# A change to a kernel

A Trainium2 kernel in Tile. Each change is traced through the code before it is run; then its result is given, and at the end why.

## The inputs

From the reference program:

~~~python
D_MODEL = 1024
BATCH = 1
SEQ = 512
DEPTH = 1
CHUNK = 64
D_MIX = D_MODEL
D_MLSTM = D_MIX // 2
N_MLSTM_HEADS = 4
DH_MLSTM = D_MLSTM // N_MLSTM_HEADS
CONV_W = 4
D_GMLP = D_MIX - D_MLSTM
N_GMLP_GROUPS = 8
DG_GMLP = D_GMLP // N_GMLP_GROUPS
GMLP_BLOCK = 128
D_IN = 4 * D_MLSTM + 2 * N_MLSTM_HEADS + 2 * D_GMLP
N_EXPERT_GROUPS = 4
EXPERTS_PER_GROUP = 8
N_EXPERTS = N_EXPERT_GROUPS * EXPERTS_PER_GROUP
TOP_K = 2
D_FF_EXPERT = 512
MOE_BLOCK = 128
EPS = 1e-6
DEPTH_2 = 2
N_MIXERS = 2
N_HGRN_LAYERS = (DEPTH_2 + 1) // 2
N_ATTN_LAYERS = DEPTH_2 // 2
HGRN_EXPAND = 128
HGRN_HEADS = D_MODEL // HGRN_EXPAND
HGRN_KEY_DIM = HGRN_EXPAND
HGRN_VAL_DIM = D_MODEL // HGRN_HEADS
HGRN_QK_WIDTH = HGRN_HEADS * HGRN_KEY_DIM
HGRN_V_WIDTH = HGRN_HEADS * HGRN_VAL_DIM
HGRN_IN_WIDTH = 2 * HGRN_QK_WIDTH + 2 * HGRN_V_WIDTH
HGRN_CHUNK = 64
ATTN_HEAD_DIM = 128
DILATED_GROUPS = ((128, 1), (512, 4), (2048, 16))
HEADS_PER_GROUP = 4
N_GROUPS = len(DILATED_GROUPS)
def setup_inputs(seed=0):
    out = dict(first_inputs(seed))
    for name, value in second_inputs(seed + 1).items():
        if name != "x":
            out[name + "_2"] = value
    return out
def setup_inputs(seed=0):
    import zlib
    import numpy as np
    out = dict(_drawn_inputs(seed))
    spreads = {}
    factors = {'b_igate': 64.0,
     'g_gmlp_v': 128.384,
     'b_spatial': 200.0,
     'b_router_group': 3.001,
     'b_router_expert': 3.042,
     'norm_mix_2': 3.174,
     'norm_ffn_2': 3.084,
     'hgrn_lb_logits_2': 2.816,
     'hgrn_out_norm_2': 4.092,
     'final_norm_2': 7.119}
    for name, (base, spread) in spreads.items():
        noise = np.random.default_rng([zlib.crc32(name.encode()), seed]).standard_normal(out[name].shape)
        drawn = base * np.exp(spread * noise) if base else spread * noise
        out[name] = __import__('jax').numpy.asarray(drawn.astype(out[name].dtype))
    for name, factor in factors.items():
        out[name] = (out[name] * factor).astype(out[name].dtype)
    return out
~~~

## The kernel

This version passes the check below. Parts that the changes do not touch are left out, as marked.

~~~python
from contextlib import ExitStack
import math
import numpy as np
import concourse.bass as bass
import concourse.tile as tile
from concourse import mybir
import concourse._compat as _compat
def _warn_once_fixed(msg, *args, **kwargs):
    pass
_compat.warn_once_per_call_stack = _warn_once_fixed
_compat.log.warn_once_per_call_stack = _warn_once_fixed
FT = mybir.dt.float32
FR = mybir.dt.float32r
BF = mybir.dt.bfloat16
I32 = mybir.dt.int32
AF = mybir.ActivationFunctionType
OP = mybir.AluOpType
AX = mybir.AxisListType
ET = mybir.EngineType
PSUM = bass.MemoryType.PSUM
EPS = 1e-6
MAGIC = float(0x5F3759DF)
def unit_list(ws):
    return [(w, u) for w in ws for u in range(2)]
class Kern:
    def __init__(s, tc, a):
        s.tc, s.nc, s.a = tc, tc.nc, a
        s.slot = 0
    def after(s, later, earlier):
        s.tc.add_manual_dep(later.ins, earlier.ins.name,
                            mybir.DependencyInfo(mybir.DependencyClass.NoSync, mybir.DependencyReason.DATA),
                            reason="issue order")
    def rsqrt(s, ss, scale, n, out=None, pool=None):
        v, sm = s.nc.vector, pool or s.small
        m = sm.tile([128, n], FT, name=f"rs_m{n}")
        v.tensor_scalar(m, ss, scale, EPS, op0=OP.mult, op1=OP.add)
        if out is None:
            y = sm.tile([128, n], FT, name=f"rs_y{n}")
# ... lines 39 to 42 left out
        t = sm.tile([128, n], FT, name=f"rs_t{n}")
# ... lines 44 to 50 left out
        return y
    def evac_split(s, H, L, src, g=None, eng=None, then=None):
        eng = eng or s.nc.vector
        if g is None:
# ... lines 55 to 64 left out
    def wload(s, src, parts=None, w=None):
# ... lines 66 to 70 left out
        if tag is None:
            w = []
            for i, nm in enumerate(("wH", "wL")):
                t = s.whl.tile([128, 1024], FR, name=nm)
# ... lines 75 to 77 left out
        else:
            pool, tag = tag
            w = pool.tile([128, 2048], FT, name="raw", tag=tag, bufs=1)
# ... lines 81 to 90 left out
    def wgain(s, src):
        pool, tag = s.slots[s.slot % len(s.slots)]
        s.slot += 1
        w = pool.tile([128, 2048], FT, name="raw", tag=tag, bufs=1)
        return s.row_bcast(w[:, 0:1024], src, 1024)
    def part(s, w, k):
        if isinstance(w, list):
            w, k = w[k // 2], k % 2
        return w[:, k * 512:(k + 1) * 512]
    def wsplit(s, w, u, g=None, eng=None, then=None):
        with s.tc.high_priority(offset=s.ahead):
            H = s.whl.tile([128, 1024], FR, name="wH", bufs=s.wbufs)
            L = s.whl.tile([128, 1024], FR, name="wL", bufs=s.wbufs)
            if g is None:
                s.evac_split(H, L, w[:, u * 1024:(u + 1) * 1024], None, eng)
            else:
                for k in range(2):
                    s.evac_split(H[:, k * 512:(k + 1) * 512], L[:, k * 512:(k + 1) * 512],
                                 w[:, u * 1024 + k * 512:u * 1024 + (k + 1) * 512], g[:, k:k + 1], eng, then)
        return H, L
    def split_x(s):
        H = s.xp.tile([128, 8, 512], FR, name="xH")
        L = s.xp.tile([128, 8, 512], FR, name="xL")
        return H, L
    def transpose_rows(s, h, i, x, halves=(0, 4)):
        nc = s.nc
        for k in halves:
            ps = s.ps.tile([128, 4, 128], FT, name="aux")
            for kk in range(4):
                nc.tensor.transpose(ps[:, kk, :], h[:, i, (k + kk) * 128:(k + kk + 1) * 128], s.ident)
            sl = (slice(None), slice(k, k + 4), slice(i * 128, (i + 1) * 128))
            r = s.evac_split(x[0][sl], x[1][sl], ps)
        return r
    def row_scales(s, h, rc, i, c=None, then=None, halves=False):
        nc = s.nc
        c = i if c is None else c
        sq = s.junk.tile([128, 1024], BF, name="junk")
        ss = s.small.tile([128, 1], FT, name="ss")
        if halves:
            s2 = s.small.tile([128, 1], FT, name="ss")
# ... lines 131 to 139 left out
    def finish(s, h, pool, gain, out):
        nc = s.nc
        split = (0, 0, 1024, 512)
        def scale(i):
            o = pool.tile([128, 1024], FT, name="o", bufs=4)
            r = s.small.tile([128, 1], FT, name="r1")
            c = split[i]
            if c:
                nc.gpsimd.tensor_mul(o[:, :c], h[:, i, :c], gain[:, :c])
            return o, r, s.row_scales(h, r, i, 0, halves=i == 3)
        def store(i, o, r, then=None):
            c, rows = split[i], slice(i * 128, (i + 1) * 128)
            if c:
                t = nc.scalar.activation(o[:, :c], o[:, :c], AF.Copy, scale=r)
                if then:
                    s.after(t, then)
                (nc.scalar if i == 3 else nc.sync).dma_start(out[rows, :c], o[:, :c])
            if c < 1024:
                nc.vector.scalar_tensor_tensor(o[:, c:], h[:, i, c:], r, gain[:, c:], op0=OP.mult, op1=OP.mult)
                nc.sync.dma_start(out[rows, c:], o[:, c:])
# ... lines 160 to 162 left out
        o3, r3, then = scale(3)
        store(2, o2, r2, then)
        store(3, o3, r3)
    def spread(s, rc, pool, then=None):
        ps = s.ps.tile([128, 4, 128], FT, name="aux")
        for i in range(4):
            t = s.nc.tensor.transpose(ps[:, i], rc[:, i:i + 1].to_broadcast([128, 128]), s.ident)
            if then:
                s.after(t, then)
        rb = pool.tile([128, 512], FT, name="rb")
        s.nc.scalar.copy(rb, ps.rearrange("p a b -> p (a b)"))
        return rb
    def norm_x(s, h):
        x = s.split_x()
        rc = s.small.tile([128, 4], FT, name="rc", bufs=2)
        with s.tc.high_priority(offset=400):
            for i in range(4):
                s.transpose_rows(h, i, x)
        for i in range(4):
            s.row_scales(h, rc, i)
        return x, rc
    def col(s, pool, src, n, name):
        t = pool.tile([128, n], FT, name=name)
        s.nc.scalar.dma_start(t, src)
        return t
    def dense(s, units, act, token_major, ks=None, blocks=False, g=None, order=None, pre=None):
        nc = s.nc
        out = []
        for _ in range(4):
            o = s.pm.tile([128, 512], FT, name="mm")
# ... lines 193 to 195 left out
        W = dict(pre or {})
        def split(ui):
            if ui not in W:
                w, u = units[ui]
                W[ui] = s.wsplit(w, u, None if g is None else g[:, 2 * ui:2 * ui + 2])
            return W[ui]
        seen = [0] * 4
        s.mms = []
        for k, j in order or [(k, j) for k in range(n) for j in range(4)]:
            H, L = split(k // 2)
# ... lines 206 to 220 left out
    def add_h(s, h, i, n, o, rc=None):
        hs = h[:, i, n * 512:(n + 1) * 512]
        with s.tc.high_priority(offset=s.evac):
            if rc is None:
                s.added = s.nc.vector.tensor_add(hs, o, hs)
            else:
                s.added = s.nc.vector.scalar_tensor_tensor(hs, o, rc[:, i:i + 1], hs, op0=OP.mult, op1=OP.add)
    def out_rows(s, h, w, act, k0=0, rc=None):
        nc = s.nc
        W = [s.wsplit(w, n) for n in range(2)]
        aH, aL = act
        for i in range(4):
            js = slice(i * 128, (i + 1) * 128)
            for n in range(2):
                o = s.pm.tile([128, 512], FT, name="mm")
                H, L = W[n]
# ... lines 237 to 241 left out
    def out_tiles(s, h, ws, act, rc=None):
        W = [[s.wsplit(w, u) for u in range(2)] for w in ws]
        aH, aL = act
        for i in range(4):
            js = slice(i * 128, (i + 1) * 128)
            for n in range(2):
                o = s.pm.tile([128, 512], FT, name="mm")
                for k in range(4):
                    H, L = W[n][k // 2]
# ... lines 251 to 254 left out
    def out_half(s, h, n, w, act, ks, rc=None, tiles=False):
        order = [(k, i) for i in range(4) for k in range(4)] if tiles else None
        o = s.dense(unit_list([w]), act, True, ks=ks, order=order)
        for i in range(4):
            s.add_h(h, i, n, o[i], rc)
    def row_bcast(s, t, src, n):
        s.nc.scalar.dma_start(t, bass.AP(tensor=src.tensor, offset=src.offset, ap=[[0, 128], [1, n]]))
        return t
    def bcast(s, pool, src, n, tag="big", bufs=3):
        t = pool.tile([128, n], FT, name="bc", tag=tag, bufs=bufs)
        return s.row_bcast(t, src, n)
def mixer(s, h, later):
# ... lines 267 to 276 left out
    rc = s.small.tile([128, 4], FT, name="rc", bufs=2)
# ... lines 278 to 281 left out
    cv = cst.tile([128, 8, 4], FT, name="cv")
    nc.scalar.dma_start(cv, a["conv"])
    wif = s.wk.tile([128, 8, 128], FT, name="wif", tag="big", bufs=2)
    nc.scalar.dma_start(wif, a["w_if"])
    bif = cst.tile([4, 2], FT, name="bif")
    nc.scalar.dma_start(bif, a["b_if"])
    gv = s.bcast(cst, a["g_gmlp_v"], 512, "gv", 1)
    gy = cst.tile([128, 8], FT, name="gy")
    nc.scalar.dma_start(gy, a["g_y"])
    bs = cst.tile([128, 8], FT, name="bs")
    nc.scalar.dma_start(bs, a["b_sp"])
    wsp = cst.tile([128, 8, 128], FT, name="wsp")
    nc.scalar.dma_start(wsp, a["w_sp"])
    sel = cst.tile([36, 4, 128], FR, name="sel")
# ... lines 296 to 298 left out
    va = cst.tile([128, 4, 4, 130], FT, name="va")
# ... lines 300 to 305 left out
    qk = cst.tile([128, 8, 512], FT, name="qk")
    xp = s.wk.tile([128, 2, 515], FT, name="xpad", tag="big", bufs=2)
    v.memset(xp[:, :, 0:3], 0.0)
    for c in range(2):
        o = s.dense(unit_list([s.wload(a["w_in"][2 * c + 2 + i]) for i in range(2)]), x, False, g=g1)
        for j in range(4):
# ... lines 312 to 314 left out
            acc = s.wk.tile([128, 512], FT, name="t2")
# ... lines 316 to 320 left out
    wH = s.whl.tile([128, 8, 128], FR, name="wH")
    wL = s.whl.tile([128, 8, 128], FR, name="wL")
    for k in range(8):
        s.evac_split(wH[:, k], wL[:, k], wif[:, k], g1[:, k:k + 1])
    gp = s.pm.tile([128, 512], FT, name="mm")
# ... lines 326 to 328 left out
    ir = cst.tile([4, 512], FT, name="ir")
    lf = cst.tile([4, 512], FT, name="lf")
# ... lines 331 to 333 left out
    so = cst.tile([128, 4, 512], FT, name="so")
# ... lines 335 to 337 left out
    ab = s.wk.tile([4, 512], FT, name="row")
    v.tensor_scalar(ab, lf, 0.0, None, op0=OP.min)
    t = s.wk.tile([4, 512], FT, name="row")
# ... lines 341 to 344 left out
    M = cst.tile([4, 512], FT, name="M")
    v.tensor_tensor_scan(M, lf, ir, 0.0, op0=OP.add, op1=OP.max)
    ones = s.wk.tile([4, 512], FT, name="row")
    v.memset(ones, 1.0)
    rowA, colB = [], cst.tile([128, 4, 4], FT, name="colB")
    pc = s.ps.tile([128, 8, 4], FT, name="aux")
    for J in range(4):
        n = 512 - 128 * J
        r = s.wk.tile([4, 512], FT, name="rowA", tag="row")[:, :n]
        v.tensor_tensor_scan(r, ones[:, :n], lf[:, 128 * J:], 0.0, op0=OP.mult, op1=OP.add)
        cb = s.wk.tile([4, 128], FT, name="cb")
        v.tensor_sub(cb, ir[:, 128 * J:128 * J + 128], r[:, 0:128])
        v.tensor_sub(r, r, M[:, 128 * J:])
        rs = cst.tile([36, n], FR, name=f"rowA{J}")
# ... lines 359 to 364 left out
    eM = cst.tile([128, 4, 4], FT, name="eM")
    nc.scalar.activation(eM, pc[:, 4:8], AF.Exp, scale=-1.0)
    z = so.rearrange("p i (h d) -> p i h d", h=4)
    nq = cst.tile([128, 4, 4], FT, name="nq")
    for hd in range(4):
        PT = []
        for J in range(4):
            n = 512 - 128 * J
            S = s.ps.tile([128, 512], FT, name="aux")
            nc.tensor.matmul(S[:, :n], qk[:, 4 + hd, 128 * J:128 * J + 128], qk[:, hd, 128 * J:], start=True, stop=True)
            R = s.ps.tile([128, 512], FT, name="aux")
            nc.tensor.matmul(R[:, :n], sel[:, hd], rowA[J], start=True, stop=True)
            E = s.wk.tile([128, 512], FT, name="t2")
# ... lines 378 to 380 left out
            pt = s.wk.tile([128, n], FT, name=f"pt{J}")
            v.scalar_tensor_tensor(pt, S[:, :n], 128.0 ** -0.5, E[:, :n], op0=OP.mult, op1=OP.mult)
            PT.append(pt)
        for I0 in (0, 2):
            N = s.ps.tile([128, 2, 130], FT, name="aux")
# ... lines 386 to 391 left out
    vg = cst.tile([128, 4, 512], FT, name="vg")
    o = s.dense(unit_list([s.wload(a["w_in"][8 + i]) for i in range(2)]), x, True, g=g1)
    vss = cst.tile([128, 4], FT, name="vss")
    for i in range(4):
        nc.scalar.activation(vg[:, i], o[i], AF.Gelu_apprx_tanh, scale=rc[:, i:i + 1])
        sq = s.wk.tile([128, 512], FT, name="t2")
# ... lines 398 to 401 left out
    u = cst.tile([128, 4, 512], FT, name="u")
# ... lines 403 to 405 left out
    aq = cst.tile([128, 4, 4], FT, name="aq")
# ... lines 407 to 410 left out
    zss = cst.tile([128, 4, 4], FT, name="zss")
    zz = so
    for i in range(4):
        sq = s.wk.tile([128, 512], FT, name="t2")
# ... lines 415 to 422 left out
    for g in range(8):
        gs = slice(g * 64, (g + 1) * 64)
        mx = s.ps.tile([128, 4, 64], FT, name="aux")
        nc.tensor.matmul(mx, wsp[:, g], vg[:, :, gs], start=True, stop=True)
        v.scalar_tensor_tensor(u[:, :, gs], mx, bs[:, g:g + 1], u[:, :, gs], op0=OP.add, op1=OP.mult)
    gss = cst.tile([128, 4, 8], FT, name="gss")
    for i in range(4):
        sq = s.wk.tile([128, 512], FT, name="t2")
# ... lines 431 to 436 left out
    def y_T(src, k0):
        for e in range(4):
            ps = s.ps.tile([128, 512], FT, name="aux")
            for i in range(4):
                nc.tensor.transpose(ps[:, i * 128:(i + 1) * 128], src[:, i, e * 128:(e + 1) * 128], s.ident)
            s.evac_split(yT[0][:, k0 + e], yT[1][:, k0 + e], ps, gy[:, k0 + e:k0 + e + 1])
    def out_part(k0):
        for n in range(2):
            s.out_half(h, n, s.wload(a["w_out"][(k0 // 4) * 2 + n]), yT, [k0, k0 + 1, k0 + 2, k0 + 3], tiles=(k0 == 4 and n == 1))
# ... lines 446 to 453 left out
    def half(cols):
        return c(w[:, cols].reshape(2, 4, 128, 512).transpose(0, 2, 1, 3).reshape(2, 128, 2048))
# ... lines 456 to 476 left out
NE, CAP, NB = 32, 64, 16
TWICE = 22
def moe_tables(s):
    nc, a, v, rt = s.nc, s.a, s.nc.vector, s.rt
    g2 = s.col(rt, a["norm2_g"], 8, "g2")
    wr = rt.tile([128, 8, 36], FT, name="wr")
    nc.scalar.dma_start(wr, a["w_rt"])
    brt = rt.tile([128, 36], FT, name="brt")
    nc.scalar.dma_start(brt, bass.AP(tensor=a["b_rt"].tensor, offset=a["b_rt"].offset, ap=[[0, 128], [1, 36]]))
    tab = rt.tile([128, 3, 128], FT, name="tab")
    nc.scalar.dma_start(tab, a["moe_tab"])
    io = rt.tile([128, 512], FT, name="io")
    nc.scalar.dma_start(io, a["iota512"])
    order = rt.tile([128, 2, 128], BF, name="order")
    starts = rt.tile([128, 32], BF, name="starts")
# ... lines 492 to 500 left out
def moe(s, h, tables, early):
    nc, a, tc = s.nc, s.a, s.tc
    v = nc.vector
    mo, wk, late, sd = s.mo, s.wk, s.late, s.sd
    g2, wr, brt, tab, io, order, starts = tables
# ... lines 506 to 508 left out
    def T(name, *shape, p=128, dt=FT):
        t = mo.tile([p, *shape], dt, name=name)
        return t
    rc = s.small.tile([128, 4], FT, name="rc", bufs=2)
    def logits(i):
        xt = late.tile([128, 8, 128], FT, name="xg", bufs=2)
        for k in (0, 4):
            ps = s.ps.tile([128, 4, 128], FT, name="aux")
# ... lines 517 to 522 left out
        lt = s.pm.tile([36, 128], FT, name="dn", bufs=4)
        for k in range(8):
            nc.tensor.matmul(lt, wr[:, k], xt[:, k], start=(k == 0), stop=(k == 7))
        lc = wk.tile([36, 128], FT, name="lc", bufs=2)
        nc.scalar.copy(lc, lt)
        pl = s.pm.tile([128, 36], FT, name="gu", bufs=2)
# ... lines 529 to 532 left out
    A = T("A", 4, 32, dt=BF)
    E = T("E", 2, 4, 32)
# ... lines 535 to 538 left out
        def maximum(x, powers, m, e, f):
            v.tensor_reduce(m[:, c], x, axis=AX.X, op=OP.max)
            v.scalar_tensor_tensor(e, x, m[:, c], powers, op0=OP.is_equal, op1=OP.mult, accum_out=sm[:, f, c])
        def first(out, e, f, op):
            v.tensor_scalar(out, e, 2.0, sm[:, f, c], op0=OP.mult, op1=op)
# ... lines 544 to 556 left out
    eg, pg, d, q = T("eg", 4, 4), T("pg", 4), T("d", 4), T("q", 4)
    def weigh(i, then):
        c = slice(i, i + 1)
        s.after(v.tensor_sub(eg[:, i], gl[:, i], gm[:, c].to_broadcast([128, 4])), then)
        nc.scalar.activation(eg[:, i], eg[:, i], AF.Exp, accum_out=pg[:, c])
        v.tensor_sub(d[:, c], m2[:, c], m1[:, c])
        nc.scalar.activation(d[:, c], d[:, c], AF.Exp)
        nc.scalar.copy(sd[:, i, 0:1], rc[:, c])
        first = T("first", 32)
        v.scalar_tensor_tensor(first, E[:, 0, i], 1.0, eid, op0=OP.mult, op1=OP.mult, accum_out=sd[:, i, 2:3])
        v.scalar_tensor_tensor(q[:, c], d[:, c], 1.0, pg[:, c], op0=OP.add, op1=OP.mult)
        v.reciprocal(q[:, c], q[:, c])
        v.tensor_mul(sd[:, i, 4:5], q[:, c], d[:, c])
        v.tensor_sub(sd[:, i, 3:4], q[:, c], sd[:, i, 4:5])
    rank = T("rank", 5, 32)
    slot, sq = T("slot", 2, 4), T("sq", 5, 2, 4)
    xs = [T(f"xs{i}", 1024) for i in range(2)]
    for x in xs:
        nc.gpsimd.memset(x, 0.0)
    def onehots():
        return wk.tile([128, 4, 128], FT, name="oh", bufs=1)
    oh = onehots()
    def place(i):
        p = s.pm.tile([128, 2, 32], FT, name="dn", bufs=4)
# ... lines 581 to 588 left out
        for e in range(2):
            r = v.scalar_tensor_tensor(oh[:, i, 64 * e:64 * e + 64], io[:, 0:64], rank[:, i, e:e + 1],
                                       A[:, i, e:e + 1].to_broadcast([128, 64]), op0=OP.is_equal, op1=OP.mult)
        return r
    def side_of(oh):
        ps = s.pm.tile([128, 16], FT, name="dn", bufs=4)
        for i in range(4):
            nc.tensor.matmul(ps, oh[:, i], sd[:, i], start=(i == 0), stop=(i == 3))
        k = wk.tile([128, 16], FT, name="kept", bufs=3)
        nc.scalar.copy(k, ps)
        return k
    def at_slots(sl, cols, n):
        oh = onehots()
        for i in range(4):
            for j in range(0, 128, n):
                o = oh[:, i, j:j + n]
                v.tensor_scalar(o, cols, sl[:, 0, i:i + 1], None, op0=OP.is_equal)
                v.scalar_tensor_tensor(o, cols, sl[:, 1, i:i + 1], o, op0=OP.is_equal, op1=OP.add)
        return oh
    def prepare(p):
        side = side_of(at_slots(sq[:, p // 4], io[:, 128 * (p % 4):128 * (p % 4) + 128], 128))
        at = wk.tile([128, 1], I32, name="at", bufs=2)
        v.tensor_scalar(at, side[:, 5:6], 1024.0, None, op0=OP.add)
        nc.gpsimd.indirect_dma_start(xs[p % 2], None, s.rows, bass.IndirectOffsetOnAxis(ap=at, axis=0),
                                     bounds_check=511, oob_is_err=False)
        return side
    def warm(n):
        pw = s.pm.tile([128, 512], FT, name="dn", bufs=4)
        for i in range(n):
            nc.tensor.matmul(pw, s.ident, io, start=True, stop=True)
    for i in range(4):
        nc.scalar.dma_start(s.rows[i * 128:(i + 1) * 128], h[:, i])
        with tc.high_priority(offset=(400, 400, 0, 400)[i]):
# ... lines 622 to 627 left out
    def first_pair():
        xg = late.tile([128, 8, 128], FT, name="xg", bufs=2)
        pss = []
        for k in (0, 4):
            ps = s.ps.tile([128, 4, 128], FT, name="aux")
            for kk in range(4):
                for i in range(4):
                    nc.tensor.matmul(ps[:, kk], h[:, i, (k + kk) * 128:(k + kk + 1) * 128], oh[:, i],
                                     start=(i == 0), stop=(i == 3))
            pss.append(ps)
        return xg, pss, side_of(oh)
    def slots(last):
        cn = rank[:, 4]
# ... lines 641 to 645 left out
        mv, by = T("mv", 32), T("by", 1)
# ... lines 647 to 651 left out
        past = wk.tile([128, 32, 512 // CAP - 1], FT, name="past", tag="pq", bufs=1)
# ... lines 653 to 664 left out
        v.tensor_scalar(base, mv, float(CAP), None, op0=OP.mult)
        v.scalar_tensor_tensor(d1, d1, float((NE + NB - 1) * CAP), base, op0=OP.add, op1=OP.subtract)
        x, t1, t2 = rank[:, 0:4], l1, T("t2", 4, 32)
        def wide(y):
            return y[:, None].to_broadcast([128, 4, 32])
        v.scalar_tensor_tensor(t1, x, float(CAP), wide(d1), op0=OP.is_ge, op1=OP.mult)
# ... lines 671 to 674 left out
        q = wk.tile([128, 2, 4, 32], FT, name="pq", tag="pq", bufs=1)
        v.tensor_mul(q, E, t1[:, None].to_broadcast([128, 2, 4, 32]))
        f = wk.tile([128, 2, 4], FT, name="pf", bufs=1)
# ... lines 678 to 686 left out
        b1 = late.tile([128, NB, 32], FT, name="b1", tag="ot", bufs=2)
        b2 = late.tile([128, NB, 32], FT, name="b2", tag="ot", bufs=2)
        bb = row[:, 100:100 + NB, None].to_broadcast([128, NB, 32])
        s.after(v.tensor_tensor(b1, ob[:, None, :].to_broadcast([128, NB, 32]), bb, op=OP.is_le), last)
        s.after(v.tensor_tensor(b2, oe[:, None, :].to_broadcast([128, NB, 32]), bb, op=OP.is_gt), last)
        v.tensor_mul(b1, b1, b2)
        v.tensor_tensor(b1, b1, eid[:, None, :].to_broadcast([128, NB, 32]), op=OP.mult)
# ... lines 694 to 700 left out
    def aside(side, m, e):
        ax = wk.tile([128, 3], FT, name="ax", bufs=3)
        v.tensor_copy(ax[:m, 0:2], side[:m, 0:2])
        v.scalar_tensor_tensor(ax[:m, 2:3], side[:m, 2:3], e, side[:m, 3:4], op0=OP.is_equal, op1=OP.mult)
        v.tensor_add(ax[:m, 2:3], ax[:m, 2:3], side[:m, 4:5])
        return ax
    def gains(xg, k, ps, m):
        return v.tensor_tensor(xg[:, k:k + 4, :m], ps[:, :, :m], g2[:, k:k + 4, None].to_broadcast([128, 4, m]), op=OP.mult)
    def turn(x, side, e):
        xg = late.tile([128, 8, 128], FT, name="xg", bufs=2)
        for k in (0, 4):
            ps = s.ps.tile([128, 4, 128], FT, name="aux")
            for kk in range(4):
                nc.tensor.transpose(ps[:, kk], x[:, (k + kk) * 128:(k + kk + 1) * 128], s.ident)
            gains(xg, k, ps, 128)
        return xg, aside(side, 128, e)
    def turn_over(sl, e):
        side = side_of(at_slots(sl, io[:, 0:CAP], CAP))
        at = wk.tile([128, 1], I32, name="at", bufs=2)
        v.scalar_tensor_tensor(at, side[:, 5:6], 2.0, tab[:, 1, 110:111], op0=OP.mult, op1=OP.add)
        x = wk.tile([128, 512], FT, name="xo", tag="pq", bufs=1)
        nc.gpsimd.memset(x, 0.0)
        nc.gpsimd.indirect_dma_start(x, None, s.rows.rearrange("t (b n) -> (t b) n", b=2),
                                     bass.IndirectOffsetOnAxis(ap=at, axis=0), bounds_check=1023, oob_is_err=False)
        xg = late.tile([128, 8, 128], FT, name="xg", bufs=2)
        ps = s.ps.tile([128, 4, 128], FT, name="aux")
        for k in range(4):
            nc.tensor.transpose(ps[:, k], x[:, k * 128:(k + 1) * 128], s.ident)
        for b in range(2):
            gains(xg, 4 * b, ps[:, :, 64 * b:], CAP)
        return xg, aside(side, CAP, e)
    def hidden(pg_, pu, ax, m, between=None):
        sg = wk.tile([128, 512], FT, name="sg", bufs=1)
        nc.scalar.activation(sg[:m], pg_, AF.Silu, scale=ax[:m, 0:1])
        v.scalar_tensor_tensor(sg[:m], pu, ax[:m, 0:1], sg[:m], op0=OP.mult, op1=OP.mult)
        if between:
            between()
        pt = s.ps.tile([128, 4, 128], FT, name="aux")
        for f in range(4):
            nc.tensor.transpose(pt[:, f, :m], sg[:m, f * 128:(f + 1) * 128], s.ident[:m, :m])
        hT = late.tile([128, 4, 128], FT, name="hT", bufs=1)
        nc.scalar.copy(hT[:, :, :m], pt[:, :, :m])
        ot = late.tile([128, 512], FR, name="ot", bufs=2)
        v.tensor_scalar(ot[:m], io[:m], ax[:m, 1:2], None, op0=OP.is_equal)
        return hT, ot
    def weighted(y, ax, m):
        yH = late.tile([128, 512], FR, name="yH", bufs=2)
        yL = late.tile([128, 512], FR, name="yL", bufs=2)
        s.evac_split(yH[:m], yL[:m], y, ax[:m, 2:3])
        return yH, yL
    def scatter(n, y, ot, m, then=None):
        for i in range(4):
            pc = s.pm.tile([128, 512], FT, name="dn", bufs=4)
            for k, r in enumerate(y):
                t = nc.tensor.matmul(pc, ot[:m, i * 128:(i + 1) * 128], r[:m], start=(k == 0), stop=(k == 1))
                if then:
                    s.after(t, then)
            s.add_h(h, i, n, pc)
    pending = []
    def flush():
        for f in pending:
            f()
        pending.clear()
    def gate_up():
        return [s.pm.tile([128, 512], FT, name="gu", bufs=2) for _ in range(2)]
    def mlp(xg, ax, W, extra=None, then=None):
        gu, gx, room = gate_up(), [None, None], extra and fold_pair(False)
        def part(w, hf, k):
            return s.part(W[0][w][hf], k)
        for w in range(2):
            for k in range(8):
                for b, ww in enumerate(W):
                    nc.tensor.matmul(gu[w][64 * b:64 * b + 64], xg[:, k, 64 * b:64 * b + 64],
                                     s.part(ww[w][k // 4], k % 4), start=(k == 0), stop=(k == 7))
            if extra:
                gx[w] = half_sums(extra[0], part, w, room[w])
        hT, ot = hidden(*gu, ax, 128, flush)
        r = then and then()
        y = []
        for n in range(2):
            pd = s.pm.tile([128, 512], FT, name="dn", bufs=4)
            for f in range(4):
                for b, ww in enumerate(W):
                    m = nc.tensor.matmul(pd[64 * b:64 * b + 64], hT[:, f, 64 * b:64 * b + 64], s.part(ww[2][n], f),
                                         start=(f == 0), stop=(f == 3))
            y.append(weighted(pd, ax, 128))
        pending.append(lambda: [scatter(n, y[n], ot, 128, m) for n in range(2)])
        if extra:
            rest(gx, extra[1], part)
        return r
    def fold_pair(inner):
        if inner:
            return [late.tile([64, 512], FT, name="fold", tag="ot", bufs=2) for _ in range(2)]
        return [s.junk.tile([64, 512], FT, name="fold", tag="junk"), wk.tile([64, 512], FT, name="fold", tag="pq", bufs=1)]
    def fold(ps, t):
        nc.scalar.copy(t, ps[64:128])
        v.tensor_add(t, ps[0:64], t)
        return t
    def half_sums(xg, part, w, t):
        ps = s.pm.tile([128, 512], FT, name="dn", bufs=4)
        for k in range(4):
            for b in range(2):
                nc.tensor.matmul(ps[64 * b:64 * b + 64], xg[:, k + 4 * b, :CAP], part(w, b, k),
                                 start=(k == 0), stop=(k == 3))
        return fold(ps, t)
    def rest(gu, ax, part, inner=False):
        hT, ot = hidden(*gu, ax, CAP, flush)
        room = fold_pair(inner)
        for n in range(2):
            pd = s.pm.tile([128, 512], FT, name="dn", bufs=4)
            for f in range(2):
                for b in range(2):
                    nc.tensor.matmul(pd[64 * b:64 * b + 64], hT[:, f + 2 * b, :CAP], part(2, n, f + 2 * b),
                                     start=(f == 0), stop=(f == 1))
            scatter(n, weighted(fold(pd, room[n]), ax, CAP), ot, CAP)
    def loads(E2):
        W = [([None] * 2, [None] * 2, [None] * 2) for _ in range(2)]
        def load(w, hf, b, e):
            src = a[("w_gate", "w_up", "w_down")[w]][bass.ds(e, 1), hf].rearrange("a p n -> p (a n)")
            W[b][w][hf] = s.wload(src)
        return W, [lambda w=w, hf=hf, b=b, e=e: load(w, hf, b, e)
                   for w in range(3) for hf in range(2) for b, e in enumerate(E2)]
    def overflow_block(it):
        hot = wk.tile([128, NB], FT, name="hot", bufs=1)
        eb = wk.tile([128, 1], FT, name="eb", bufs=1)
        v.scalar_tensor_tensor(hot, row[:, 100:100 + NB], count, ef, op0=OP.is_equal, op1=OP.mult, accum_out=eb)
        v.tensor_scalar(count, count, 1.0, None, op0=OP.add)
        now = wk.tile([128, 2, 4], FT, name="now", bufs=1)
        v.tensor_copy(now, slot)
        v.tensor_scalar(slot, slot, -float(CAP), None, op0=OP.add)
        e = nc.values_load(ei[0:1, bass.ds(it, 1)], engines=(ET.SP,), min_val=0, max_val=NE - 1,
                           skip_runtime_bounds_check_because=why)
        xo, ao = turn_over(now, eb[0:CAP])
        pieces = []
        def part(w, hf, k):
            t = late.tile([128, 512], FR, name="piece", tag=("yH", "yL")[len(pieces) % 2], bufs=2)
            t = t.bitcast(FT)
            pieces.append(t)
            src = a[("w_gate", "w_up", "w_down")[w]][bass.ds(e, 1), hf].rearrange("a p n -> p (a n)")
            nc.sync.dma_start(t, src[:, k * 512:(k + 1) * 512])
            return t
        room = fold_pair(True)
        rest([half_sums(xo, part, w, room[w]) for w in range(2)], ao, part, True)
    def expert(j):
        return nc.values_load(ei[0:1, j:j + 1], engines=(ET.SP,), min_val=0, max_val=NE - 1,
                              skip_runtime_bounds_check_because=why)
    why = "sums of one-hots over the experts"
    ahead = len(s.slots) - 12
    W, ls = loads((0, 1))
# ... lines 850 to 852 left out
    for l in ls[:ahead]:
        l()
    xg, pss, side = first_pair()
    for k, ps in enumerate(pss):
        last = gains(xg, 4 * k, ps, 128)
    ei, ef, places, pairs = slots(last)
    count = T("count", 1)
    v.memset(count, 0.0)
    cur = xg, aside(side, 128, pairs[:, 0:1])
    side = prepare(1)
    extra = nx = None
    for p in range(16):
        if p == 15:
# ... lines 866 to 869 left out
        if p == 1:
            W = W1
# ... lines 872 to 882 left out
        def then():
            if p == 15:
                return None, None
            r = turn(xs[(p + 1) % 2], side, pairs[:, p + 1:p + 2])
            x = turn_over(sq[:, 4], places[0:CAP, TWICE:TWICE + 1]) if 2 * p + 2 == TWICE else None
            return r + (prepare(p + 2) if p < 14 else None,), x
        cur, x = mlp(*cur, W, extra, then)
        if p < 15:
            cur, side = cur[:2], cur[2]
        extra = x
    early()
    flush()
def pack_moe(I):
# ... lines 896 to 910 left out
    t[:, 1, 36:64] = 1
    t[:, 1, 100:105] = (0, 512, 1024, 1536, (NE + NB) * CAP)
    t[:, 1, 110] = 2048 + np.arange(128) // 64
    t[:, 1, 64 + TWICE] = 1
    t[:, 2] = np.triu(np.ones((128, 128)), 1)
    d["moe_tab"] = t
    d["iota512"] = np.tile(np.arange(512, dtype=np.float32), (128, 1))
    return d
def ffn(s, h, gain, w_in, w_dn):
# ... lines 920 to 922 left out
    def up_chunk(c):
        H = s.hp.tile([128, 4, 512], FR, name="hidH", bufs=2)
        L = s.hp.tile([128, 4, 512], FR, name="hidL", bufs=2)
        n = 4 if c < 5 else 2
        sg = s.hp.tile([128, 4, 512], FT, name="sg", bufs=2)
# ... lines 928 to 939 left out
    def down_chunk(c, hid):
        if c == 4:
            whl, s.whl, s.wbufs = s.whl, s.hp, 4
            s.out_tiles(h, [s.wload(w_dn[2 * c + n]) for n in range(2)], hid, rc)
            s.whl, s.wbufs = whl, 3
        elif c < 5:
            for n in range(2):
                s.out_half(h, n, s.wload(w_dn[2 * c + n]), hid, range(4), rc)
        else:
            s.out_rows(h, s.wload(w_dn[10]), hid, 0, rc)
    prev = None
    for c in (5, 0, 1, 2, 3, 4):
        cur = up_chunk(c)
# ... lines 953 to 956 left out
def between(s, h, gbc):
    x = s.split_x()
    first = None
    with s.tc.high_priority(offset=400):
# ... lines 961 to 966 left out
    r1 = s.small.tile([128, 4], FT, name="rc", bufs=2)
    r2 = s.small.tile([128, 4], FT, name="rc", bufs=2)
    for i in range(4):
        s.row_scales(h, r1, i, then=first)
# ... lines 971 to 975 left out
def hgrn(s, h, gain, x, rc):
    nc, v, a = s.nc, s.nc.vector, s.a
    cst, wk, hp = s.hc, s.wk, s.hp
    lt = cst.tile([128, 3, 8], FT, name="lt")
    nc.scalar.dma_start(lt, a["lb"])
    lm = cst.tile([128, 8], FT, name="lm")
# ... lines 982 to 985 left out
    ls = cst.tile([128, 8], FT, name="ls")
    v.tensor_add(ls, lt[:, 1], lt[:, 2])
    oml = cst.tile([128, 8], FT, name="oml")
    v.tensor_add(lm, ls, lt[:, 0])
    v.reciprocal(lm, lm)
    lb = cst.tile([128, 8], FT, name="lb")
    v.tensor_mul(lb, lt[:, 0], lm)
    v.tensor_mul(oml, ls, lm)
    og = cst.tile([128, 1], FT, name="og")
    nc.scalar.dma_start(og, a["hgrn_og"])
    cm = cst.tile([128, 512], FT, name="cm")
    nc.scalar.dma_start(cm, a["chunk_mask"])
    lvm = cst.tile([128, 5, 64], I32, name="lvm")
    nc.scalar.dma_start(lvm.bitcast(FT), a["level_mask"])
    dg = cst.tile([128, 64], FT, name="dg")
    nc.scalar.dma_start(dg, a["diag64"])
    pairs, npair = [], [0]
    for i in range(4):
        t = cst.tile([128, 4, 128], FT, name=f"pair{i}")
        nc.gpsimd.memset(t[64:128, :, 0:64], 0.0)
        pairs.append(t)
    def load(c):
        return [s.wload(a["hgrn_w"][2 * c + i]) for i in range(2)]
    def features(u):
# ... lines 1010 to 1019 left out
        for j in range(2):
            col = slice(2 * u + j, 2 * u + j + 1)
            b = hp.tile([128, 512], FT, name="b", bufs=4)
            with s.tc.high_priority(offset=s.evac):
                v.tensor_mul(b, o[2 + j], rb)
            kt = hp.tile([128, 512], FT, name="key", bufs=3)
# ... lines 1026 to 1029 left out
        for j in range(2):
            q = hp.tile([128, 512], FT, name="qs", bufs=4)
# ... lines 1032 to 1035 left out
        for j in range(2):
            col = slice(2 * u + j, 2 * u + j + 1)
            q, kt, _, b = hd[j]
            t = wk.tile([128, 512], FT, name="t2", bufs=s.t2)
            nc.scalar.activation(t, b, AF.Ln, bias=lb[:, col], scale=oml[:, col])
            v.tensor_tensor_scan(b, cm, t, 0.0, op0=OP.mult, op1=OP.add)
            ck = hp.tile([128, 512], FT, name="ck", bufs=3)
# ... lines 1043 to 1046 left out
    def values(u):
        o = s.dense(unit_list(load(2 * u + 1)), x, True, g=gain)
        vt = hp.tile([128, 4, 256], FT, name="vt", bufs=2)
        gs = hp.tile([128, 4, 256], FT, name="gs", bufs=2)
        for i in range(4):
            nc.scalar.activation(vt[:, i], o[i][:, 0:256], AF.Copy, scale=rc[:, i:i + 1])
        for i in range(4):
            nc.scalar.activation(gs[:, i], o[i][:, 256:512], AF.Silu, scale=rc[:, i:i + 1])
        return vt, gs
    def scores(q, k, ck, b):
        A = hp.tile([128, 4, 64], FT, name="A", bufs=2)
        P = pairs[npair[0] % 4]
        npair[0] += 1
        def products(ps, kk, qq):
            for c in range(4):
                for p in range(2):
                    cs = slice(c * 128 + 64 * p, c * 128 + 64 * p + 64)
                    nc.tensor.matmul(ps[64 * p:64 * p + 64, c], kk[:, cs], qq[:, cs], start=True, stop=True)
        ps = s.ps.tile([128, 4, 64], FT, name="aux")
        products(ps, k, q)
        v.tensor_mul(A, ps, dg[:, None, :].to_broadcast([128, 4, 64]))
        for lv, w in enumerate((1, 2, 4, 8, 16, 32, 64)):
            n = 256 // w
            def V(t):
                return t.rearrange("p (n u w) -> p n u w", u=2, w=w)
            D = wk.tile([128, 512], FT, name="D", tag="t2", bufs=s.t2)
# ... lines 1073 to 1077 left out
            ps = s.ps.tile([128, 4, 64], FT, name="aux")
# ... lines 1079 to 1098 left out
        eT = s.small.tile([128, 2], FT, name="eT")
        nc.scalar.activation(eT, b3[:, 1:3, 127], AF.Exp)
        K = wk.tile([128, 6, 128], FT, name="K", bufs=1)
# ... lines 1102 to 1107 left out
        Q = wk.tile([128, 384], FT, name="Q", tag="t2", bufs=s.t2)
        nc.scalar.activation(Q, b[:, 128:512], AF.Exp)
        v.tensor_mul(Q, Q, q[:, 128:512])
        C = hp.tile([128, 6, 128], FT, name="C", bufs=4)
        for p0 in (0, 3):
            ps = s.ps.tile([128, 3, 128], FT, name="aux")
            for p in range(3):
                I = ((1, 2, 3), (2, 3, 3))[p0 // 3][p]
# ... lines 1116 to 1119 left out
    def read(j, ABC, vt, gs, ss):
        P, C = ABC
        hs = slice(j * 128, (j + 1) * 128)
        po = s.ps.tile([128, 4, 128], FT, name="aux")
        for I in range(4):
# ... lines 1125 to 1128 left out
        y = hp.tile([128, 4, 128], FT, name="y", bufs=2)
        v.tensor_mul(y, po, gs[:, :, hs])
        sq = s.junk.tile([128, 4, 128], BF, name="sq", tag="junk")
# ... lines 1132 to 1134 left out
    def finish(Y):
        yT = hp.tile([128, 2, 512], FR, name="hyH", bufs=2), hp.tile([128, 2, 512], FR, name="hyL", bufs=2)
        for j in range(2):
            ps = s.ps.tile([128, 4, 128], FT, name="aux")
            for i in range(4):
                nc.tensor.transpose(ps[:, i], Y[j][:, i], s.ident)
            s.evac_split(yT[0][:, j], yT[1][:, j], ps.rearrange("p a b -> p (a b)"), og[:, 0:1])
        return yT
    def out(u, yT):
        s.out_rows(h, s.wload(a["hgrn_wo"][u]), yT)
    Y, yT, rb = [], [], None
    for u in range(4):
        hd = features(u)
        S = [scores(*hd[j]) for j in range(2)]
# ... lines 1149 to 1151 left out
        ss = hp.tile([128, 8], FT, name="ss8", bufs=1)
# ... lines 1153 to 1158 left out
def attn(s, h, gain, x, rc):
# ... lines 1160 to 1163 left out
    cs = cst.tile([128, 2, 512], FT, name="cs")
    nc.scalar.dma_start(cs, a["rope"])
    am = cst.tile([128, 4, 128], FT, name="am")
    nc.scalar.dma_start(am, a["attn_mask"])
    sel = cst.tile([36, 4, 128], FR, name="sel")
# ... lines 1169 to 1171 left out
    rp = cst.tile([128, 4], FT, name="rp")
    pt = s.ps.tile([128, 4, 128], FT, name="aux")
# ... lines 1174 to 1176 left out
    def rope(ps, dst):
        t = wk.tile([128, 512], FT, name="t2", bufs=s.t2)
        nc.scalar.copy(t[0:64], ps[64:128])
        nc.scalar.copy(t[64:128], ps[0:64])
        v.tensor_mul(dst, ps, cs[:, 0])
        v.tensor_mul(t, t, cs[:, 1])
        v.tensor_add(dst, dst, t)
    PT = {}
    mx = cst.tile([128, 3, 4, 4], FT, name="mx")
    ls = cst.tile([128, 3, 4, 4], FT, name="ls")
    def weigh(g, j, q, k):
        nk = 2 if g == 0 else 1
        S = wk.tile([128, 4, nk, 128], FT, name="S", tag="big" if g == 0 else "t2", bufs=2 if g == 0 else s.t2)
        if g == 0:
            for n0 in (0, 2):
                ps = s.ps.tile([128, 2, 2, 128], FT, name="aux")
# ... lines 1193 to 1201 left out
        else:
            ps = s.ps.tile([128, 4, 128], FT, name="aux")
# ... lines 1204 to 1214 left out
        nm = s.small.tile([128, 4], FT, name="nm")
# ... lines 1216 to 1221 left out
    def turn(g, j, S):
        nk = 2 if g == 0 else 1
        for e in range(nk):
            ps = s.ps.tile([128, 4, 128], FT, name="aux")
            n0 = 1 if (nk == 2 and e == 0) else 0
            for n in range(n0, 4):
                nc.tensor.transpose(ps[:, n], S[:, n, e], s.ident)
            t = hp.tile([128, 4, 128], FT, name="PT", tag="s2", bufs=s.s2)
            nc.scalar.copy(t[:, n0:], ps[:, n0:])
            PT[g, j, e] = t
    for g in range(3):
        qk = []
        for kind in range(2):
            i0 = (kind * 3 + g) * 2
            o = s.dense(unit_list([s.wload(a["attn_w"][i0 + i]) for i in range(2)]), x, False, g=gain)
            for j in range(4):
                t = hp.tile([128, 512], FT, name="qk", tag="s2", bufs=s.s2)
# ... lines 1239 to 1242 left out
        for j in range(5):
            S = weigh(g, j, qk[j], qk[4 + j]) if j < 4 else None
# ... lines 1245 to 1248 left out
    for st, src in (("m", mx), ("l", ls)):
        for g in range(3):
            ps = s.ps.tile([128, 512], FT, name="aux")
            for n in range(4):
                nc.tensor.transpose(ps[0:4, n * 128:(n + 1) * 128], src[:, g, n], s.ident)
            t = hp.tile([4, 512], FT, name="row", tag="s2", bufs=s.s2)
# ... lines 1255 to 1259 left out
    M = hp.tile([4, 512], FT, name="rowM", tag="s2", bufs=s.s2)
# ... lines 1261 to 1269 left out
    for g in range(3):
        v.tensor_mul(rows["m", g], rows["m", g], M)
        t = hp.tile([36, 512], FR, name="row", tag="s2", bufs=s.s2)
# ... lines 1273 to 1275 left out
    V = []
    for g in range(3):
# ... lines 1278 to 1281 left out
        for i in range(4):
            t = hp.tile([128, 512], FT, name="vt", tag="s2", bufs=s.s2)
# ... lines 1284 to 1286 left out
    for g in range(3):
# ... lines 1288 to 1290 left out
        elif g == 2:
            oT = hp.tile([128, 4, 512], FR, name="oH"), hp.tile([128, 4, 512], FR, name="oL")
        g0 = 4 if g == 1 else 0
        for j in range(4):
            pb = s.ps.tile([128, 512], FT, name="aux")
            nc.tensor.matmul(pb, sel[:, j], rows["w", g], start=True, stop=True)
            bc = wk.tile([128, 512], FT, name="t2", bufs=s.t2)
            nc.scalar.copy(bc, pb)
            po = s.ps.tile([128, 4, 128], FT, name="aux")
# ... lines 1300 to 1318 left out
    def half(w):
        return w.reshape(2, 4, 128, 512).transpose(0, 2, 1, 3).reshape(2, 128, 2048)
    def out(w):
        return w.reshape(4, 128, 2, 512).transpose(2, 1, 0, 3).reshape(2, 128, 2048)
    def rows(w):
        return w.reshape(2, 128, 2, 512).transpose(1, 2, 0, 3).reshape(1, 128, 2048)
# ... lines 1325 to 1332 left out
        ps = []
# ... lines 1334 to 1337 left out
        ps = [out(wd[512 * q:512 * q + 512]) for q in range(5)]
# ... lines 1339 to 1370 left out
def build(tc, a, out):
# ... lines 1372 to 1376 left out
    with ExitStack() as top:
        def pool(c, name, bufs=1, **kw):
            return c.enter_context(tc.tile_pool(name=name, bufs=bufs, reuse_waits="tile", **kw))
# ... lines 1380 to 1385 left out
        h = cst.tile([128, 4, 1024], FT, name="h")
        s.sd = cst.tile([128, 4, 16], FT, name="sd")
        dram = pool(top, "dram", space=bass.MemoryType.DRAM)
        s.rows = dram.tile([512, 1024], FT, name="rows")
        s.ident = cst.tile([128, 128], FT, name="ident")
        nc.scalar.dma_start(s.ident, a["ident"])
        gn = cst.tile([128, 5, 8], FT, name="gn")
        def tables():
            nc.scalar.dma_start(gn, a["norms"])
            nc.vector.tensor_mul(gn[:, 0], gn[:, 0], gn[:, 4])
            return moe_tables(s)
        with ExitStack() as c1:
# ... lines 1398 to 1404 left out
            with ExitStack() as c:
# ... lines 1406 to 1412 left out
                def early():
                    s.slots, s.slot = own, 0
                    parts = [[], []]
                    s.first = [s.wload(a["hgrn_w"][0], parts)]
                    for p in parts:
                        nc.sync.dma_start(*p[0])
                    s.first.append(s.wload(a["hgrn_w"][1]))
                    s.gbc = s.wgain(a["final_g"])
                    s.pre = {}
                    presplit(0)
                def presplit(i, then=None):
                    s.ahead = 0
                    s.pre[i] = s.wsplit(*unit_list(s.first)[i], gn[:, 0, 2 * i:2 * i + 2], None if i else nc.gpsimd, then)
                    s.ahead = 300
                s.presplit = presplit
                moe(s, h, rt[0], early)
        s.slots = own
        s.slot = 0
# ... lines 1431 to 1448 left out
def pack(inputs):
    I = {k: np.asarray(v) for k, v in inputs.items()}
    d = {"x": np.ascontiguousarray(I["x"][0]), "ident": np.eye(128, dtype=np.float32)}
    d.update(pack_mixer(I))
    d.update(pack_moe(I))
    d.update(pack_blk2(I))
    return d
def kernel(**inputs):
# ... lines 1457 to 1460 left out
    for name, x in pack(inputs).items():
        x = np.ascontiguousarray(x)
        arrays[f"in_{name}_dram"] = x
        args[name] = nc.dram_tensor(f"in_{name}_dram", x.shape, mybir.dt.from_np(x.dtype), kind="ExternalInput").ap()
    out = nc.dram_tensor("out_0_dram", (512, 1024), FT, kind="ExternalOutput").ap()
# ... lines 1466 to 1470 left out
~~~

## The check

Each version is built for the chip and then run in the instruction-level simulator with its race detector on. The run must end, and the outputs must be finite and agree with the reference within bounds. A version can fail by a data race, a semaphore race, a deadlock, NaN or inf, wrong values, a read of memory that it has not written, or a refusal by the build. The simulator fills memory that was never written with NaN and refuses most reads of bytes that still belong to an earlier tile. Tile gives a tile its slot at its first write; tiles of one tag take their slots in the order in which the code first writes them, while other ready work may be reordered; a deadlock over slots is found when the kernel is built.

## Change 1, to the kernel above

~~~diff
--- before.py
+++ after.py
@@ -590,10 +590,13 @@
             r = v.scalar_tensor_tensor(oh[:, i, 64 * e:64 * e + 64], io[:, 0:64], rank[:, i, e:e + 1],
                                        A[:, i, e:e + 1].to_broadcast([128, 64]), op0=OP.is_equal, op1=OP.mult)
         return r
-    def side_of(oh):
+    def side_of(oh, then=None):
         ps = s.pm.tile([128, 16], FT, name="dn", bufs=4)
         for i in range(4):
-            nc.tensor.matmul(ps, oh[:, i], sd[:, i], start=(i == 0), stop=(i == 3))
+            t = nc.tensor.matmul(ps, oh[:, i], sd[:, i], start=(i == 0), stop=(i == 3))
+            if then:
+                s.after(t, then)
+        s.sided = t
         k = wk.tile([128, 16], FT, name="kept", bufs=3)
         nc.scalar.copy(k, ps)
         return k
@@ -605,8 +608,10 @@
                 v.tensor_scalar(o, cols, sl[:, 0, i:i + 1], None, op0=OP.is_equal)
                 v.scalar_tensor_tensor(o, cols, sl[:, 1, i:i + 1], o, op0=OP.is_equal, op1=OP.add)
         return oh
-    def prepare(p):
-        side = side_of(at_slots(sq[:, p // 4], io[:, 128 * (p % 4):128 * (p % 4) + 128], 128))
+    def in_pair(p):
+        return at_slots(sq[:, p // 4], io[:, 128 * (p % 4):128 * (p % 4) + 128], 128)
+    def prepare(p, oh, then):
+        side = side_of(oh, then)
         at = wk.tile([128, 1], I32, name="at", bufs=2)
         v.tensor_scalar(at, side[:, 5:6], 1024.0, None, op0=OP.add)
         nc.gpsimd.indirect_dma_start(xs[p % 2], None, s.rows, bass.IndirectOffsetOnAxis(ap=at, axis=0),
@@ -711,7 +716,7 @@
         for k in (0, 4):
             ps = s.ps.tile([128, 4, 128], FT, name="aux")
             for kk in range(4):
-                nc.tensor.transpose(ps[:, kk], x[:, (k + kk) * 128:(k + kk + 1) * 128], s.ident)
+                s.turned = nc.tensor.transpose(ps[:, kk], x[:, (k + kk) * 128:(k + kk + 1) * 128], s.ident)
             gains(xg, k, ps, 128)
         return xg, aside(side, 128, e)
     def turn_over(sl, e):
@@ -763,19 +768,22 @@
         pending.clear()
     def gate_up():
         return [s.pm.tile([128, 512], FT, name="gu", bufs=2) for _ in range(2)]
-    def mlp(xg, ax, W, extra=None, then=None):
+    def mlp(xg, ax, W, extra, then, midway):
         gu, gx, room = gate_up(), [None, None], extra and fold_pair(False)
         def part(w, hf, k):
             return s.part(W[0][w][hf], k)
         for w in range(2):
             for k in range(8):
                 for b, ww in enumerate(W):
-                    nc.tensor.matmul(gu[w][64 * b:64 * b + 64], xg[:, k, 64 * b:64 * b + 64],
-                                     s.part(ww[w][k // 4], k % 4), start=(k == 0), stop=(k == 7))
+                    t = nc.tensor.matmul(gu[w][64 * b:64 * b + 64], xg[:, k, 64 * b:64 * b + 64],
+                                         s.part(ww[w][k // 4], k % 4), start=(k == 0), stop=(k == 7))
+                if (w, k) == (1, 3):
+                    midway(t)
             if extra:
                 gx[w] = half_sums(extra[0], part, w, room[w])
         hT, ot = hidden(*gu, ax, 128, flush)
-        r = then and then()
+        s.sided = None
+        r = then()
         y = []
         for n in range(2):
             pd = s.pm.tile([128, 512], FT, name="dn", bufs=4)
@@ -783,6 +791,8 @@
                 for b, ww in enumerate(W):
                     m = nc.tensor.matmul(pd[64 * b:64 * b + 64], hT[:, f, 64 * b:64 * b + 64], s.part(ww[2][n], f),
                                          start=(f == 0), stop=(f == 3))
+                    if s.sided and not n and not f:
+                        s.after(m, s.sided)
             y.append(weighted(pd, ax, 128))
         pending.append(lambda: [scatter(n, y[n], ot, 128, m) for n in range(2)])
         if extra:
@@ -859,7 +869,8 @@
     count = T("count", 1)
     v.memset(count, 0.0)
     cur = xg, aside(side, 128, pairs[:, 0:1])
-    side = prepare(1)
+    oh = in_pair(1)
+    side = None
     extra = nx = None
     for p in range(16):
         if p == 15:
@@ -880,13 +891,19 @@
             nrem = nc.values_load(ei[0:1, NB:NB + 1], min_val=0, max_val=NB - 1, skip_runtime_bounds_check_because=why)
             with tc.For_i(0, nrem, 1) as it:
                 overflow_block(it)
+        if 0 < p < 14:
+            oh = in_pair(p + 2)
         def then():
             if p == 15:
                 return None, None
             r = turn(xs[(p + 1) % 2], side, pairs[:, p + 1:p + 2])
-            x = turn_over(sq[:, 4], places[0:CAP, TWICE:TWICE + 1]) if 2 * p + 2 == TWICE else None
-            return r + (prepare(p + 2) if p < 14 else None,), x
-        cur, x = mlp(*cur, W, extra, then)
+            nxt = prepare(p + 2, oh if p else in_pair(2), s.turned) if p < 14 else None
+            return r + (nxt,), turn_over(sq[:, 4], places[0:CAP, TWICE:TWICE + 1]) if 2 * p + 2 == TWICE else None
+        def midway(t):
+            nonlocal side
+            if not p:
+                side = prepare(1, oh, t)
+        cur, x = mlp(*cur, W, extra, then, midway)
         if p < 15:
             cur, side = cur[:2], cur[2]
         extra = x
~~~

### Trace

1. Hunks in order.
 - `side_of(oh, then=None)`: optional issue-order edges on four PE matmuls into a "dn" PSUM tile; records `s.sided`.
 - `prepare` splits into `in_pair(p)` (Vector writes to the tag "oh", bufs=1) and `prepare(p, oh, then)` (PE, copy to "kept", `at`, indirect DMA to `xs[p % 2]`).
 - `turn`: stores `s.turned`.
 - `mlp`: `then` and `midway` become required; `midway(t)` is called at (w, k) = (1, 3); `s.sided = None` comes before `then()`; edges go on the first down matmuls.
 - Before the loop: `oh = in_pair(1)`, `side = None`.
 - In the loop: `in_pair(p + 2)` for 0 < p < 14; `then` calls `prepare` before `turn_over`; `midway` fills `side` at p = 0.

2. Names. `side` is a local of `moe`, so `nonlocal side` in the nested `midway` binds it. At p = 0, `then` reads `side` after gate/up has ended, and `midway` has run at w=1, k=3, so `side` is a tile and not `None`. From p = 0 on, `cur, side = cur[:2], cur[2]` takes `nxt` from `r + (nxt,)`; `turn` returns two items, so `cur[2]` exists. At p = 14 `nxt` is None, and `then` at p = 15 returns before it would use it. The return value is still the pair (r, x). Rebinding `oh` in `moe` also changes what `place` and `first_pair` would see; `first_pair()` returned before the rebind, and the ranking is done by the time `slots(last)` returns. The one printed call of `mlp` passes all six arguments.

3. Which table goes to which pair? Before: `prepare(p+2)` with `sq[:, (p+2)//4]` and columns 128*((p+2)%4).
 - p = 0: `in_pair(1)` gives sq[:,0], io[128:256]; inline `in_pair(2)` gives sq[:,0], io[256:384].
 - p = 1: `in_pair(3)`, then `prepare(3, oh, ...)`. p = 7: `in_pair(9)`, sq[:,2], io[128:256].
 - p = 13: `in_pair(15)`, sq[:,3], io[384:512]; p = 14: none and `prepare` is skipped.
 The destination parity `xs[p % 2]` uses the same number p+2. `turn(xs[(p + 1) % 2], ...)` at p reads the other buffer. The values are the same.

4. Slot of "oh", one buffer. For this slot it is enough that the order of first writes never puts a new tile before the last reader of the old one.
 - The placement tile: last read in `first_pair` by `side_of(oh)`, then `in_pair(1)` is written.
 - p = 0: `in_pair(1)` is read in `midway`; `in_pair(2)` is evaluated as an argument inside `then`, after that, and its reader follows at once.
 - p = 1: `in_pair(3)` is written before `mlp`, after p = 0's reader; it is read in `then`.
 - p = 10: 2p+2 = 22 = TWICE. `in_pair(12)` is live. If `turn_over` came first, its `at_slots` would need the only slot before `prepare(12)` had read it. The new code computes `nxt` first and evaluates `turn_over(...)` in the return tuple afterwards, so the slot is free. Then p = 11 writes `in_pair(13)` after it.
 This closes for the printed main loop.

5. The overflow loop also calls `turn_over`, so it needs "oh". `with tc.For_i(0, nrem, 1)` stands in a branch whose condition is left out, before `in_pair(p + 2)`. At the top of any iteration p ≥ 1 the previous table has been consumed, since `prepare` ran in the previous `then` (for p = 15, in that of p = 13). Only at p = 0 would `in_pair(1)` still be live there. The condition is not printed, so this stays an open risk and not a finding.

6. Do the order edges form a cycle? All are PE to PE and go from later code to earlier code.
 - p = 0: the side matmuls of pair 1 follow gate/up (w=1, k=3, b=1). They need `in_pair(1)` from Vector, which depends on nothing later.
 - Side matmuls of pair 2 follow `s.turned`, the last transpose of `turn(xs[1])`. Those need the indirect DMA of pair 1, which needs side 1's copy and `at`, all earlier in the code. `in_pair(2)` on Vector waits for side 1's matmuls, also earlier.
 - The n=0, f=0 down matmuls follow `s.sided`. Side 2 does not read anything made by those down matmuls. `hT`, `ot` and the flushed scatters are produced before `then()`.
 - p = 10: `s.sided` is the `turn_over` matmul, which was called without `then`; it is still earlier in the code. p = 14 and 15: `s.sided` was reset to None, so there is no stale edge.
 Each wait points backwards; no cycle appears.

7. PSUM. The midway side tile is a fifth user between `gu` accumulations, but it takes a "dn" slot (bufs=4), and at p = 0 `pending` is empty and `extra` is None, so no other "dn" tile of `mlp` is open. Its `start=True` clears bits in its own bank; per the Trainium skill's page on PSUM, the clearing covers only the 2 KiB bank holding the output, on the quadrants written. The open `gu` groups lie in other tiles, and a PSUM tile is padded to a bank. The half-accumulated `gu[1]` is not touched.

8. Small buffers. "kept" has 3: at p = 10 the old `side` is last read by `aside` in `turn`, the new `nxt` lives on, and `turn_over`'s is transient after it: two live. "at" has 2, each consumed by its DMA. "pq": `turn_over`'s `x` is allocated at the same place relative to the folds; `in_pair` uses no "pq". "xg" has 2: at p = 10 `turn` takes one and `turn_over` the one freed by the finished gate/up, as the swap moves no "xg" allocation.

9. Does the delayed gather race on `xs[1]`? It is zeroed by `nc.gpsimd.memset(x, 0.0)` earlier, written by the DMA in `midway`, and read by the transposes in `then`. Tile tracks these accesses and supplies the semaphores; the NoSync edges only add same-engine order and replace no wait. `prepare(3)` writes `xs[1]` at p = 1, after p = 0's transposes in code order, so that write-after-read is tracked. `s.rows` is written before any gather. Out-of-range rows are still skipped by `bounds_check=511`, leaving finite data.

10. Operands are the same instructions on the same engines and no tile grows, so no new legality or space question arises.

11. Weighing: the riskiest new access is the early write of `in_pair(p + 2)` into the single "oh" slot across p = 10, closed by `nxt = prepare(...)` standing before `turn_over`. The residue is the unseen condition on the overflow loop, harmful only at p = 0. The forecast is that the version passes.

Verdict before the run: it passes the check (chance of passing: 83 in 100).

### Result

The version passed the check. It also gave the right result on a Trainium2 chip.

## Why change 1 passed

A near version deadlocked:

~~~text
DeadlockException: Deadlock detected!
Tile oh_4214 (needed by I-4215, InstTensorScalarPtr from kernel.py::608) is waiting for a slot of tag 'oh' (without tag= or offset=, a tile's tag is its name) of pool 'wk2' (bufs=1); all of that tag's slots are held by oh_4110.
Tile raw_4601 (needed by I-4602, InstDMACopy from kernel.py::89) is waiting for a slot of tag 'm9' of pool 'raw2' (bufs=1); all of that tag's slots are held by raw_4098.
If the tiles on a line above must be live at the same time, raise bufs= for their tag or give some of them another tag.
  line 1483, in kernel: with tile.TileContext(nc) as tc:
~~~

From that version to this one:

~~~diff
--- before.py
+++ after.py
@@ -898,6 +898,6 @@
                 return None, None
             r = turn(xs[(p + 1) % 2], side, pairs[:, p + 1:p + 2])
-            x = turn_over(sq[:, 4], places[0:CAP, TWICE:TWICE + 1]) if 2 * p + 2 == TWICE else None
-            return r + (prepare(p + 2, oh if p else in_pair(2), s.turned) if p < 14 else None,), x
+            nxt = prepare(p + 2, oh if p else in_pair(2), s.turned) if p < 14 else None
+            return r + (nxt,), turn_over(sq[:, 4], places[0:CAP, TWICE:TWICE + 1]) if 2 * p + 2 == TWICE else None
         def midway(t):
             nonlocal side
~~~

The tag "oh" in `onehots()` has `bufs=1`, and the change now writes a pair's table early. `if 0 < p < 14: oh = in_pair(p + 2)` runs before `mlp`, while its reader `side_of(oh, then)` runs inside `then`. At p = 10, `2 * p + 2 == TWICE` holds, so `turn_over` builds a second table through `at_slots` while the one from `in_pair(12)` may still be unread.

The line that keeps this right is `nxt = prepare(p + 2, oh if p else in_pair(2), s.turned) if p < 14 else None`. It stands before the return that evaluates `turn_over(...)`, so the four side matmuls read the first table before the second needs the slot.

The near version called `turn_over` first. Its message says that `oh_4214` waits for the only slot of tag 'oh', held by `oh_4110`. These are the tables of `turn_over` and `in_pair(12)`: the two versions differ only in the order of `turn_over` and `prepare`, which reads the table of `in_pair(12)`, and `turn_over` runs in `then` only at p = 10. The line on `raw_4601` and tag 'm9' is likely a weight load stuck behind the same stop.

The rule comes from the code and the message: a slot is freed only after the old tile's last reader, and a reader that the code places after the new tile's first write cannot free it if it has to wait for that write or for work behind it, as here, where both calls of `side_of` first write tiles of the tag "dn", in code order. The build finds this, so the near version yields no program for a chip.

The trace in hindsight. The forecast was right, and step 4 decided it: it names p = 10, the single slot and the order of `nxt` before `turn_over`, which is what the near version's message confirms.

Step 7 is false in "a fifth user between `gu` accumulations": in that call the side tile is the third tile of `s.pm`, after the two of `gate_up()`. Its conclusion stands, since the tile takes its own "dn" slot.

Step 5 rested on the left-out condition around `tc.For_i`; the pass settles that this loop does not deadlock on "oh" in the build. The pass and the chip run agree with steps 6 and 9 on the order edges and the early gather.

To carry over. When a write to a `bufs=1` tag is moved ahead of its reader, list every other first write of that tag between the two, including those that happen in a single iteration such as p = 10, and check that the reader comes before each in code order.
